# A change to a kernel

A Trainium2 kernel in Tile. Each change is traced through the code before it is run; then its result is given, and at the end why.

## The inputs

From the reference program:

~~~python
D_MODEL = 1024
BATCH = 1
SEQ = 256
DEPTH = 2
PLE_DIM = 256
D_FF = 2816
EPS = 1e-6
ROPE_THETA = 500000.0
ROPE_FRACTION = 4
NEG_BIG = -1e30
A_HEAD_DIM = 64
A_HEADS_PER_GROUP = 4
A_GROUPS = ((128, 1), (512, 4), (2048, 16))
A_HEADS = A_HEADS_PER_GROUP * len(A_GROUPS)
A_WIDTH = A_HEADS * A_HEAD_DIM
A_OUT = A_HEADS_PER_GROUP * A_HEAD_DIM
B_HEADS = 8
B_DK = 128
B_DV = 96
B_QK_WIDTH = B_HEADS * B_DK
B_WIDTH = B_HEADS * B_DV
B_CHUNK = 32
C_HEADS = 6
C_NOPE = 128
C_ROPE = 64
C_V = 128
C_Q_RANK = 384
C_KV_RANK = 256
C_ROPE_THETA = 10000.0
C_WIDTH = C_HEADS * C_V
C_QBLOCK = 128
N_BRANCHES = 3
IN_SIZES = (A_WIDTH, A_WIDTH, A_WIDTH, B_QK_WIDTH, B_QK_WIDTH, B_WIDTH, B_WIDTH, C_Q_RANK, C_KV_RANK, C_ROPE, N_BRANCHES * D_MODEL)
IN_WIDTH = sum(IN_SIZES)
kernel_name = 'hybrid_gated_parallel_mixer_trunk'
F32 = jnp.float32
_drawn_inputs = setup_inputs
def setup_inputs(seed: int = 0) -> dict:
    key = jax.random.key(seed)
    ks = jax.random.split(key, 32)
    L = DEPTH
    D = D_MODEL
    def w(k, shape, fan_in):
        return jax.random.normal(k, shape, F32) * fan_in ** -0.5
    def gain(k, shape):
        return 1.0 + 0.05 * jax.random.normal(k, shape, F32)
    return {
        'x': jax.random.normal(ks[0], (BATCH, SEQ, D), F32),
        'p': jax.random.normal(ks[1], (DEPTH, BATCH, SEQ, PLE_DIM), F32),
        'norm_ffn1': gain(ks[2], (L, D)),
        'w_ffn1_up': w(ks[3], (L, D, 2 * D_FF), D),
        'w_ffn1_down': w(ks[4], (L, D_FF, D), D_FF),
        'norm_mix': gain(ks[5], (L, D)),
        'w_in': w(ks[6], (L, D, IN_WIDTH), D),
        'b_lb_logits': 0.1 * jax.random.normal(ks[7], (L, B_QK_WIDTH), F32),
        'b_gnorm': gain(ks[8], (L, B_DV)),
        'c_q_norm': gain(ks[9], (L, C_Q_RANK)),
        'w_c_qb': w(ks[10], (L, C_Q_RANK, C_HEADS * (C_NOPE + C_ROPE)), C_Q_RANK),
        'c_kv_norm': gain(ks[11], (L, C_KV_RANK)),
        'w_c_kvb': w(ks[12], (L, C_KV_RANK, C_HEADS * (C_NOPE + C_V)), C_KV_RANK),
        'w_branch_a': w(ks[13], (L, A_OUT, D), A_OUT),
        'w_branch_b': w(ks[14], (L, B_WIDTH, D), B_WIDTH),
        'w_branch_c': w(ks[15], (L, C_WIDTH, D), C_WIDTH),
        'w_out': w(ks[16], (L, D, D), D),
        'norm_ffn2': gain(ks[17], (L, D)),
        'w_ffn2_up': w(ks[18], (L, D, 2 * D_FF), D),
        'w_ffn2_down': w(ks[19], (L, D_FF, D), D_FF),
        'norm_ple': gain(ks[20], (L, D)),
        'w_ple_gate': w(ks[21], (L, D, D), D),
        'w_ple_proj': w(ks[22], (L, PLE_DIM, D), PLE_DIM),
        'norm_final': gain(ks[23], (D,)),
    }
def setup_inputs(seed=0):
    import zlib
    import numpy as np
    out = dict(_drawn_inputs(seed))
    spreads = {}
    factors = {'b_gnorm': 2.72,
     'c_q_norm': 8.0,
     'c_kv_norm': 5.975,
     'norm_ple': 4.914,
     'b_lb_logits': 3.3}
    for name, (base, spread) in spreads.items():
        noise = np.random.default_rng([zlib.crc32(name.encode()), seed]).standard_normal(out[name].shape)
        drawn = base * np.exp(spread * noise) if base else spread * noise
        out[name] = jnp.asarray(drawn.astype(out[name].dtype))
    for name, factor in factors.items():
        out[name] = (out[name] * factor).astype(out[name].dtype)
    return out
~~~

## The kernel

This version passes the check below. Parts that the changes do not touch are left out, as marked.

~~~python
import numpy as np
import concourse.bacc as bacc
import concourse.bass as bass
import concourse.tile as tile
from concourse import mybir
from concourse.bass_utils import run_bass_kernel_spmd
F32 = mybir.dt.float32
F32R = mybir.dt.float32r
BF16 = mybir.dt.bfloat16
I32 = mybir.dt.int32
AF = mybir.ActivationFunctionType
OP = mybir.AluOpType
AX = mybir.AxisListType
DM, SEQ, DEPTH, DFF, PLE = 1024, 256, 2, 2816, 256
# ... lines 15 to 17 left out
FB = DFF // 256
OFF_AQ, OFF_BQ, OFF_BF, OFF_BI, OFF_BG, OFF_CQ, OFF_CKV, OFF_GATE = 0, 2304, 3328, 4352, 5120, 5888, 6272, 6592
A_SCALE = 64 ** -0.5
C_SCALE = 192 ** -0.5
INPUTS = ["x", "p", "norm_ffn1", "w_ffn1_up", "w_ffn1_down", "norm_mix", "w_in", "b_lb_logits", "b_gnorm",
          "c_q_norm", "w_c_qb", "c_kv_norm", "w_c_kvb", "w_branch_a", "w_branch_b", "w_branch_c", "w_out",
# ... lines 24 to 31 left out
def shape_consts():
# ... lines 33 to 40 left out
    mask_c = np.where(np.concatenate([d > -999, d >= 0], 1), f(0), f(NEG)).astype(f)
    reset = np.broadcast_to((np.arange(512) % 32 != 0).astype(f), (128, 512))
    cf = np.concatenate([np.eye(128, dtype=f), mask_a, mask_c, reset, rope_consts(16, 500000.0),
                         rope_consts(64, 10000.0)], 1)
# ... lines 45 to 50 stand in the diff
class Build:
    def __init__(self, nc, tc, a, pools):
        self.nc, self.tc, self.a = nc, tc, a
        self.__dict__.update(pools)
    def unit(self, ap, k, n):
        nc = self.nc
        m = k * n
        raw = self.wraw.tile([128, 1024], F32, name="raw")
        nc.sync.dma_start(raw[:, :m].rearrange("p (k n) -> p k n", k=k), ap)
        return self.split_unit(raw, k, n)
    def split_unit(self, raw, k, n):
        nc = self.nc
# ... lines 63 to 70 stand in the diff
    def mm3(self, out, ah, al, bh, bl, start, stop):
        mm = self.nc.tensor.matmul
        mm(out, ah, bh, start=start, stop=False)
        mm(out, ah, bl, start=False, stop=False)
        mm(out, al, bh, start=False, stop=stop)
    def hl(self, h, l, src, gain=None):
        nc = self.nc
        if gain is None:
            nc.scalar.copy(h, src)
            nc.vector.tensor_tensor(l, src, h.bitcast(F32), op=OP.subtract)
        else:
            nc.scalar.activation(h, src, AF.Copy, scale=gain)
            nc.vector.scalar_tensor_tensor(l, src, gain, h.bitcast(F32), op0=OP.mult, op1=OP.subtract)
    def rsqrt(self, out, ss, n, cols):
        nc = self.nc
        ms = self.small.tile([128, cols], F32, name="ms", tag="ms")
        nc.vector.tensor_scalar(ms, ss, 1.0 / n, EPS, op0=OP.mult, op1=OP.add)
        nc.gpsimd.tensor_tensor(out, ms, self.mhalf[:, :cols], op=OP.pow)
    def new_xt(self):
        self.xth = [self.act.tile([128, 8, 128], F32R, name=f"xth{t}", tag=f"xth{t}") for t in range(2)]
        self.xtl = [self.act.tile([128, 8, 128], F32R, name=f"xtl{t}", tag=f"xtl{t}") for t in range(2)]
    def to_xt(self, src, t, half, gcol):
        nc = self.nc
        pt = self.pt.tile([128, 4, 128], F32, name="pt")
        for k in range(4):
            nc.tensor.transpose(pt[:, k, :], src[:, half * 512 + k * 128:half * 512 + (k + 1) * 128], self.ident)
        s = slice(half * 4, half * 4 + 4)
        if gcol is None:
            self.hl(self.xth[t][:, s, :], self.xtl[t][:, s, :], pt)
        else:
            for k in range(4):
                kk = half * 4 + k
                self.hl(self.xth[t][:, kk, :], self.xtl[t][:, kk, :], pt[:, k, :],
                        gain=self.gains[:, gcol + kk:gcol + kk + 1])
    def norm_begin(self, gcol):
        self.gcol = gcol
        if gcol is not None:
# ... lines 108 to 113 stand in the diff
        if self.gcol is not None:
            self.to_xt(self.x[:, t, :], t, half, self.gcol)
        jk = self.tm.tile([128, 512], F32, name="jk", tag="tm")
        nc.scalar.activation(jk, xs, AF.Square, accum_out=self.ss[t][:, half:half + 1])
    def norm_finish(self, t):
        nc = self.nc
        s1 = self.small.tile([128, 1], F32, name="s1", tag="s1")
        nc.vector.tensor_tensor(s1, self.ss[t][:, 0:1], self.ss[t][:, 1:2], op=OP.add)
        self.rsqrt(self.rstd[t], s1, DM, 1)
    def xmm(self, out, t, k, rh, rl, start, stop):
        self.mm3(out, self.xth[t][:, k, :], self.xtl[t][:, k, :], rh, rl, start, stop)
    def ffn(self, wup, wdown, gcol_next, mid=None):
# ... lines 126 to 132 stand in the diff
                    acc[t, half] = self.acc.tile([128, 512], F32, name="acc", tag="acc")
                for f in range(2):
# ... lines 135 to 140 stand in the diff
            for q in range(4):
                raw = self.wraw.tile([128, 1024], F32, name="raw")
                r4 = raw.rearrange("p (k s c) -> p k s c", k=2, s=2)
                for s in range(2):
                    nc.sync.dma_start(r4[:, :, s, :], self.rows(wup, q * 256, 2, s * DFF + b * 256, 256))
                us.append(self.split_unit(raw, 2, 512))
            def up(q, t):
# ... lines 148 to 195 stand in the diff
        nc = self.nc
        pin = self.tm.tile([128, 2, 256], F32, name="pin", tag="tm")
        nc.scalar.dma_start(pin, self.a["p"][i].rearrange("(t p) c -> p t c", p=128))
        pt = self.pt.tile([128, 2, 256], F32, name="pt")
        for t in range(2):
            for k in range(2):
                nc.tensor.transpose(pt[:, k, t * 128:(t + 1) * 128], pin[:, t, k * 128:(k + 1) * 128], self.ident)
        hh = self.fh.tile([128, 2, 256], F32R, name="fh")
        ll = self.fl.tile([128, 2, 256], F32R, name="fl")
        self.hl(hh, ll, pt)
        self.pp = self.act.tile([128, 2, 1024], F32, name="pp", tag="merged")
        for half in range(2):
            u = self.unit(self.rows(self.a["w_ple_proj"][i], 0, 2, half * 512, 512), 2, 512)
            for t in range(2):
                ps = self.pu.tile([128, 512], F32, name="pu")
                for k in range(2):
                    self.mm3(ps, hh[:, k, t * 128:(t + 1) * 128], ll[:, k, t * 128:(t + 1) * 128],
                             u.h[:, k, :], u.l[:, k, :], k == 0, k == 1)
                nc.scalar.copy(self.pp[:, t, half * 512:(half + 1) * 512], ps)
# ... lines 215 to 234 stand in the diff
        for t in range(2):
            for q in range(4):
                for k in range(2):
                    self.xmm(pu[t][:, :n], t, q * 2 + k, us[q].h[:, k, :], us[q].l[:, k, :],
                             q == 0 and k == 0, q == 3 and k == 1)
            evac(t, pu[t][:, :n])
    def tmt(self, name):
        return self.tm.tile([128, 512], F32, name=name, tag="tm")
    def rope(self, v, heads, cs, t, r):
# ... lines 244 to 248 left out
        b = self.tmt("rb")[:, :heads * r].rearrange("p (h r) -> p h r", h=heads)
        nc.vector.tensor_tensor(b[:, :, 0:h], v[:, :, h:r], sn, op=OP.mult)
        nc.vector.tensor_tensor(b[:, :, h:r], v[:, :, 0:h], sp, op=OP.mult)
        nc.vector.tensor_tensor(v[:, :, 0:r], v[:, :, 0:r], cos, op=OP.mult)
        nc.vector.tensor_tensor(v[:, :, 0:r], v[:, :, 0:r], b, op=OP.add)
    def softmax_part(self, P, ps, mask, m, init):
        self.nc.vector.tensor_tensor_reduce(P, ps, mask, 1.0, init, OP.add, OP.max, m)
    def branch_a_in(self, w):
        nc = self.nc
        rstd = self.rstd
        self.aqk = self.ar1.tile([128, 12, 256], F32, name="aqk", tag="ar1a")
        self.av = self.ar1.tile([128, 2, 768], F32, name="av", tag="ar1b")
        def qk(j):
            def f(t, ps):
                tt = self.tmt("aq")
                nc.scalar.activation(tt, ps, AF.Copy, scale=rstd[t])
                self.rope(tt.rearrange("p (h d) -> p h d", h=8), 8, self.rope_a, t, 16)
                pt = self.pt.tile([128, 4, 128], F32, name="pt")
                for k in range(4):
                    nc.tensor.transpose(pt[:, k, :], tt[:, k * 128:(k + 1) * 128], self.ident)
                nc.scalar.copy(self.aqk[:, 4 * j:4 * j + 4, t * 128:(t + 1) * 128], pt)
            return f
        def vv(c0, n):
            def f(t, ps):
                nc.scalar.activation(self.av[:, t, c0:c0 + n], ps, AF.Copy, scale=rstd[t])
# ... lines 274 to 281 stand in the diff
        ya = self.tm.tile([128, 2, 256], F32, name="ya", tag="tm")
        for j in range(4):
            po = self.acc.tile([128, 2, 64], F32, name="po", tag="acc")
            st = self.small.tile([128, 8], F32, name="sta", tag="sta")
            PTs = []
            for n, (qt, kb) in enumerate(((0, 0), (1, 0), (1, 1))):
                ps = self.acc.tile([128, 3, 128], F32, name="psa", tag="acc")
                for g in range(3):
                    h = 4 * g + j
                    r = slice((h % 2) * 64, (h % 2) * 64 + 64)
                    mm(ps[:, g, :], self.aqk[r, h // 2, qt * 128:(qt + 1) * 128],
                       self.aqk[r, 6 + h // 2, kb * 128:(kb + 1) * 128], start=True, stop=True)
                P = self.pp_.tile([128, 384], F32, name="P", tag="P", bufs=3)
                init = NEG if n < 2 else st[:, 1:2]
                self.softmax_part(P, ps.rearrange("p g k -> p (g k)"), self.mask_a[:, 0 if qt == kb else 1, :],
                                  st[:, n:n + 1], init)
                PTs.append(P)
            nc.vector.tensor_scalar(st[:, 3:6], st[:, 0:3], -A_SCALE, None, op0=OP.mult)
            sm = self.small.tile([128, 6], F32, name="sma", tag="sma")
            for n in range(3):
                P = PTs[n]
                b = 3 if n == 0 else 5
                nc.scalar.activation(P, P, AF.Exp, bias=st[:, b:b + 1], scale=A_SCALE, accum_out=sm[:, n:n + 1])
            nc.vector.tensor_tensor(sm[:, 1:2], sm[:, 1:2], sm[:, 2:3], op=OP.add)
            nc.vector.reciprocal(sm[:, 3:5], sm[:, 0:2])
            for n, (qt, kb) in enumerate(((0, 0), (1, 0), (1, 1))):
                pt = self.pt.tile([128, 3, 128], F32, name="pt")
                for g in range(3):
                    nc.tensor.transpose(pt[:, g, :], PTs[n][:, g * 128:(g + 1) * 128], self.ident)
                PT = self.pp_.tile([128, 3, 128], F32, name="PT", tag="PT", bufs=2)
                if n == 1:
                    nc.vector.tensor_copy(PT, pt)
                else:
                    nc.scalar.copy(PT, pt)
                for g in range(3):
                    h = 4 * g + j
                    mm(po[:, qt, :], PT[:, g, :], self.av[:, kb, h * 64:(h + 1) * 64],
                       start=(g == 0 and n < 2), stop=(g == 2 and n != 1))
# ... lines 320 to 325 stand in the diff
                nc.tensor.transpose(pt[:, k, t * 128:(t + 1) * 128], ya[:, t, k * 128:(k + 1) * 128], self.ident)
# ... lines 327 to 346 stand in the diff
                nc.scalar.activation(vB[:, t, :], ps, AF.Copy, scale=rstd[t])
            def ev_g(t, ps):
                nc.scalar.activation(sgB[:, t, :], ps, AF.Silu, scale=rstd[t])
# ... lines 350 to 370 stand in the diff
                for hh in range(2):
                    c = 8 * i + h0 + hh
                    nc.vector.tensor_scalar(lf[:, hh, :], lf[:, hh, :], self.oml[:, c:c + 1], self.lb[:, c:c + 1],
                                            op0=OP.mult, op1=OP.add)
                nc.scalar.activation(lf, lf, AF.Ln)
                cum = lf.rearrange("p h l -> p (h l)")
                nc.vector.tensor_tensor_scan(cum, self.reset, cum, 0.0, OP.mult, OP.add)
                cv = cum.rearrange("p (c l) -> p c l", l=32)
                def e_tile(nm):
                    return self.ar2.tile([128, 512], F32, name=nm, tag=nm)
                e1, e2, e4 = e_tile("e1"), e_tile("e2"), e_tile("e4")
                e3 = cum
                nc.vector.tensor_tensor(e1.rearrange("p (c l) -> p c l", l=32), cv,
                                        cv[:, :, 15:16].to_broadcast([128, 16, 32]), op=OP.subtract)
                nc.vector.tensor_tensor(e4.rearrange("p (c l) -> p c l", l=32),
                                        cv[:, :, 31:32].to_broadcast([128, 16, 32]), cv, op=OP.subtract)
                nc.scalar.activation(e2, e1, AF.Exp, scale=-1.0)
# ... lines 388 to 392 left out
                for hh in range(2):
                    c = 8 * i + h0 + hh
                    s = slice(hh * 256, (hh + 1) * 256)
                    for e in (e2, e4):
                        nc.vector.scalar_tensor_tensor(e[:, s], sgn[pr][:, hh, :], self.oml[:, c:c + 1], e[:, s],
                                                       op0=OP.mult, op1=OP.mult)
                pt = self.pt.tile([128, 512], F32, name="pt")
                for hh in range(2):
                    for t in range(2):
                        nc.tensor.transpose(pt[:, (hh * 2 + t) * 128:(hh * 2 + t + 1) * 128],
                                            qt[t][:, (2 * pr + hh) * 128:(2 * pr + hh + 1) * 128], self.ident)
# ... lines 404 to 408 left out
                at = self.at[pr]
                nc.vector.copy_predicated(at, self.mask_b[:, None, :].to_broadcast([128, 4, 128]), pa)
                pt = self.pt.tile([128, 4, 128], F32, name="pt")
# ... lines 412 to 423 left out
                S = [self.ar2.tile([128, 7, 96], F32, name="S", tag="S", bufs=2) for hh in range(2)]
                for cc in range(7):
                    t, c = divmod(cc, 4)
                    for hh in range(2):
                        u = pU[c][:, hh * 2 + t, :]
                        if cc == 0:
                            nc.scalar.copy(S[hh][:, 0, :], u)
                        else:
                            nc.vector.scalar_tensor_tensor(S[hh][:, cc, :], S[hh][:, cc - 1, :],
                                                           ends[:, hh * 8 + cc:hh * 8 + cc + 1], u,
                                                           op0=OP.mult, op1=OP.add)
                po = self.acc.tile([128, 2, 2, 96], F32, name="pob", tag="acc")
                mm(po.rearrange("p t h d -> p (t h d)"), self.zero[:, 0:128], self.zero, start=True, stop=False,
                   skip_group_check=True)
                for hh in range(2):
                    vc = (2 * pr + hh) * 96
                    for t in range(2):
                        mm(po[:, t, hh, :], at[:, hh * 2 + t, :], vB[:, t, vc:vc + 96], start=False, stop=False,
                           skip_group_check=True)
                    for cc in range(1, 8):
                        t, c = divmod(cc, 4)
                        mm(po[32 * c:32 * c + 32, t, hh, :], e3[:, hh * 256 + cc * 32:hh * 256 + cc * 32 + 32],
                           S[hh][:, cc - 1, :], start=False, stop=(hh == 1 and cc == 7), skip_group_check=True,
                           tile_position=(0, 32 * c))
                sq = self.tmt("sq")
                nc.scalar.activation(sq[:, :384], po.rearrange("p t h d -> p (t h d)"), AF.Square)
                s4 = self.small.tile([128, 4], F32, name="s4", tag="s4")
                nc.vector.tensor_reduce(s4, sq[:, :384].rearrange("p (a d) -> p a d", d=96), axis=AX.X, op=OP.add)
                r4 = self.small.tile([128, 4], F32, name="r4", tag="r4")
                self.rsqrt(r4, s4, 96, 4)
                yv = ybt[:, :, pr * 192:(pr + 1) * 192].rearrange("p t (h d) -> p t h d", h=2)
                nc.vector.tensor_tensor(yv, po, r4.rearrange("p (t h) -> p t h", t=2).unsqueeze(3)
# ... lines 456 to 461 stand in the diff
                    yb.append((self.fh.tile([128, 2, 256], F32R, name="fh"),
                               self.fl.tile([128, 2, 256], F32R, name="fl")))
                pt = self.pt.tile([128, 256], F32, name="pt")
# ... lines 465 to 474 stand in the diff
        qh = [qha[:, 0, :], qha[:, 1, :], qhb[:, 0, :]]
        ql = [qla[:, 0, :], qla[:, 1, :], qlb[:, 0, :]]
        vh = [vh[:, 0, :], vh[:, 1, :]]
        vl = [vl[:, 0, :], vl[:, 1, :]]
        kpeT = self.ar1.tile([128, 256], F32, name="kpeT", tag="kpeT")
        gq, gk = self.g_cq + 3 * i, self.g_ckv + 2 * i
        def norm_t(src, n, gc, dh, dl, t):
            jk = self.tmt("jk")
# ... lines 483 to 486 left out
            nc.vector.tensor_scalar(src, src, r, None, op0=OP.mult)
            pt = self.pt.tile([128, 4, 128], F32, name="pt")
            for k in range(n // 128):
                nc.tensor.transpose(pt[:, k, :], src[:, k * 128:(k + 1) * 128], self.ident)
            for k in range(n // 128):
                s = slice(t * 128, (t + 1) * 128)
                self.hl(dh[k][:, s], dl[k][:, s], pt[:, k, :], gain=self.gains[:, gc + k:gc + k + 1])
        def ev_q(t, ps):
            tt = self.tmt("cq")
            nc.scalar.activation(tt[:, :384], ps, AF.Copy, scale=rstd[t])
            norm_t(tt[:, :384], 384, gq, qh, ql, t)
        def ev_kv(t, ps):
            tt = self.tmt("ckv")
            nc.scalar.activation(tt[:, :320], ps, AF.Copy, scale=rstd[t])
            self.rope(tt[:, 256:320].unsqueeze(1), 1, self.rope_c, t, 64)
            nc.vector.tensor_copy(tt[:, 320:384], tt[:, 256:320])
            pt = self.pt.tile([128, 128], F32, name="pt")
# ... lines 504 to 511 stand in the diff
        knT = self.ar1.tile([128, 6, 256], F32, name="knT", tag="ar1b")
        qpe = [self.tmt("qpe") for t in range(2)]
        for hd in range(6):
            u = self.unit(self.rows(self.a["w_c_qb"][i], 0, 3, hd * 192, 192), 3, 192)
            pu = self.pu.tile([128, 512], F32, name="pu")
            for k in range(3):
                self.mm3(pu[:, 0:256], u.h[:, k, 0:128], u.l[:, k, 0:128], qh[k], ql[k], k == 0, k == 2)
            for t in range(2):
                s = slice(t * 128, (t + 1) * 128)
                for k in range(3):
                    self.mm3(pu[:, 256 + t * 64:320 + t * 64], qh[k][:, s], ql[k][:, s],
                             u.h[:, k, 128:192], u.l[:, k, 128:192], k == 0, k == 2)
            nc.scalar.copy(qnT[:, hd, :], pu[:, 0:256])
            for t in range(2):
                nc.vector.tensor_copy(qpe[t][:, hd * 64:(hd + 1) * 64], pu[:, 256 + t * 64:320 + t * 64])
        qpeT = self.ar1.tile([128, 3, 256], F32, name="qpeT", tag="qpeT")
        for t in range(2):
            self.rope(qpe[t][:, :384].rearrange("p (h d) -> p h d", h=6), 6, self.rope_c, t, 64)
            pt = self.pt.tile([128, 3, 128], F32, name="pt")
# ... lines 531 to 536 stand in the diff
            ul = u.l.rearrange("p k (h s d) -> p k h s d", h=2, s=2)
            pu = self.pu.tile([128, 2, 256], F32, name="pu")
            for hh in range(2):
                for k in range(2):
                    self.mm3(pu[:, hh, :], uh[:, k, hh, 0, :], ul[:, k, hh, 0, :], vh[k], vl[k],
                             k == 0, k == 1)
            nc.scalar.copy(knT[:, 2 * h2:2 * h2 + 2, :], pu)
            pu = self.pu.tile([128, 2, 2, 128], F32, name="pu")
            for t in range(2):
                s = slice(t * 128, (t + 1) * 128)
# ... lines 547 to 553 stand in the diff
            P = self.pp_.tile([128, 384], F32, name="P", tag="P", bufs=3)
            st = self.small.tile([128, 8], F32, name="stc", tag="stc")
            for qt in range(2):
                o = ps[:, qt * 128:128 + qt * 256]
                mm(o, qnT[:, hd, qt * 128:(qt + 1) * 128], knT[:, hd, 0:128 * (qt + 1)], start=True, stop=False)
                mm(o, qpeT[r, hd // 2, qt * 128:(qt + 1) * 128], kpeT[r, 0:128 * (qt + 1)], start=False, stop=True)
                self.softmax_part(P[:, qt * 128:128 + qt * 256], o, self.mask_c[:, 128 - 128 * qt:256],
                                  st[:, qt:qt + 1], NEG)
            nc.vector.tensor_scalar(st[:, 2:4], st[:, 0:2], -C_SCALE, None, op0=OP.mult)
            for qt in range(2):
                s = slice(qt * 128, 128 + qt * 256)
                nc.scalar.activation(P[:, s], P[:, s], AF.Exp, bias=st[:, 2 + qt:3 + qt], scale=C_SCALE,
                                     accum_out=st[:, 4 + qt:5 + qt])
            nc.vector.reciprocal(st[:, 6:8], st[:, 4:6])
            for qt in range(2):
                s = slice(qt * 128, 128 + qt * 256)
                nc.vector.tensor_scalar(P[:, s], P[:, s], st[:, 6 + qt:7 + qt], None, op0=OP.mult)
            pt = self.pt.tile([128, 3, 128], F32, name="pt")
            for n in range(3):
                nc.tensor.transpose(pt[:, n, :], P[:, n * 128:(n + 1) * 128], self.ident)
            PT = self.pp_.tile([128, 3, 128], F32, name="PT", tag="PT", bufs=2)
            nc.scalar.copy(PT, pt)
            po = self.acc.tile([128, 256], F32, name="poc", tag="acc")
            mm(po, vC[:, 0, hd * 128:(hd + 1) * 128], PT[:, 0:2, :].rearrange("p a b -> p (a b)"),
               start=True, stop=False, skip_group_check=True)
            mm(po[:, 128:256], vC[:, 1, hd * 128:(hd + 1) * 128], PT[:, 2, :], start=False, stop=True,
               skip_group_check=True)
# ... lines 581 to 622 stand in the diff
                self.to_xt(self.merged[:, t, :], t, half, None)
# ... lines 624 to 635 stand in the diff
        nc.scalar.dma_start(cf, a["const_f"])
        o = 0
        def take(n):
# ... lines 639 to 641 left out
        self.ident = take(128)
        self.mask_a = take(768).rearrange("p (a k) -> p a k", a=2)
        self.mask_c = take(256)
        self.reset = take(512)
        self.rope_a = take(64).rearrange("p (t s d) -> p t s d", t=2, s=2)
# ... lines 647 to 653 stand in the diff
            n = a[name].shape[0] * a[name].shape[1] // 128
            nc.scalar.dma_start(g[r:r + n, :], a[name].rearrange("l (k p) -> (l k) p", p=128))
            cols[name] = r
            r += n
        pt = self.pt.tile([128, 128], F32, name="pt")
        nc.tensor.transpose(pt[:, :r], g[:r, :], self.ident[:r, :r])
        self.gains = self.const.tile([128, 128], F32, name="gains")
# ... lines 661 to 663 left out
        self.mhalf = self.const.tile([128, 4], F32, name="mhalf")
        nc.vector.memset(self.mhalf, -0.5)
        self.gnorm = self.const.tile([128, 2, 96], F32, name="gnorm")
        bg = a["b_gnorm"]
        nc.gpsimd.dma_start(self.gnorm, bass.AP(tensor=bg.tensor, offset=bg.offset, ap=[[0, 128], [96, 2], [1, 96]]))
        self.at = []
        for n in range(2):
            at = self.const.tile([128, 4, 128], F32, name=f"at{n}")
            nc.vector.memset(at, 0.0)
            self.at.append(at)
        self.zero = self.const.tile([128, 384], BF16, name="zero")
# ... lines 675 to 677 left out
        self.lb = self.const.tile([128, 16], F32, name="lb")
        self.oml = self.const.tile([128, 16], F32, name="oml")
        e = self.const.tile([128, 24], F32, name="lbe")
# ... lines 681 to 683 left out
        tt(e[:, 0:8], l0, m, op=OP.subtract)
        tt(e[:, 8:16], l1, m, op=OP.subtract)
# ... lines 686 to 725 left out
        for n, bufs in POOLS.items():
            pools[n] = es.enter_context(tc.tile_pool(name=n, bufs=bufs))
        for n, bufs in (("pu", 2), ("pt", 2), ("acc", 4)):
# ... lines 729 to 746 left out
~~~

## The check

Each version is built for the chip and then run in the instruction-level simulator with its race detector on. The run must end, and the outputs must be finite and agree with the reference within bounds. A version can fail by a data race, a semaphore race, a deadlock, NaN or inf, wrong values, a read of memory that it has not written, or a refusal by the build. The simulator fills memory that was never written with NaN and refuses most reads of bytes that still belong to an earlier tile. Tile gives a tile its slot at its first write; tiles of one tag take their slots in the order in which the code first writes them, while other ready work may be reordered; a deadlock over slots is found when the kernel is built. The race detector takes semaphore waits and drains, with what follows from them, as order. Queue order serves between TensorE's matmuls and transposes, except in the row-tile case below; on another engine it does not order a compute instruction's write after an earlier compute instruction's read, whatever the distance. It also counts as data races, when nothing orders them, two engines on one PSUM bank and 32-partition quadrant, reads included; two matmuls from different row tiles of one tiling mode into one bank and quadrant; and two Pool instructions in which different Q7 cores both read or both write the same 16 partitions, the cores being counted from each operand's start partition. A wait on an engine's compute instruction covers its earlier compute instructions. Most reads of SBUF or PSUM bytes last written under another tensor's name are refused, padding included.

## Change 1, to the kernel above

~~~diff
--- before.py
+++ after.py
@@ -45,6 +45,7 @@
     mask_b = ((i // 32 == j // 32) & (i <= j)).astype(np.int32)
     return np.ascontiguousarray(cf, dtype=f), np.ascontiguousarray(mask_b)
 CONST_W = 128 + 768 + 256 + 512 + 64 + 256
+SPLIT_AHEAD = 0
 class Unit:
     def __init__(self, h, l):
         self.h, self.l = h, l
@@ -63,8 +64,9 @@
         m = k * n
         h = self.wh.tile([128, 1024], F32R, name="h")
         l = self.wl.tile([128, 1024], F32R, name="l")
-        nc.scalar.copy(h[:, :m], raw[:, :m])
-        nc.vector.tensor_tensor(l[:, :m], raw[:, :m], h[:, :m].bitcast(F32), op=OP.subtract)
+        with self.tc.high_priority(offset=SPLIT_AHEAD):
+            nc.scalar.copy(h[:, :m], raw[:, :m])
+            nc.vector.tensor_tensor(l[:, :m], raw[:, :m], h[:, :m].bitcast(F32), op=OP.subtract)
         return Unit(h[:, :m].rearrange("p (k n) -> p k n", k=k), l[:, :m].rearrange("p (k n) -> p k n", k=k))
     def rows(self, w, r0, k, c0, n):
         return w[r0:r0 + 128 * k, c0:c0 + n].rearrange("(k p) n -> p k n", p=128)
@@ -108,6 +110,16 @@
             self.new_xt()
         self.ss = [self.small.tile([128, 2], F32, name="ss", tag="ss") for t in range(2)]
         self.rstd = [self.small.tile([128, 1], F32, name="rstd", tag="rstd") for t in range(2)]
+    def norm_begin_early(self, gcol):
+        self.next = gcol
+    def norm_after(self, t, half):
+        if half == 0:
+            return
+        if t == 0:
+            self.norm_begin(self.next)
+        for h in range(2):
+            self.norm_half(t, h)
+        self.norm_finish(t)
     def norm_half(self, t, half):
         nc = self.nc
         xs = self.x[:, t, half * 512:(half + 1) * 512]
@@ -126,7 +138,6 @@
         nc = self.nc
         rstd = self.rstd
         acc = {}
-        prev = []
         def down(b, d, hT, t, first, last):
             for half in range(2):
                 if first:
@@ -135,6 +146,24 @@
                     self.mm3(acc[t, half], hT[0][:, f, t * 128:(t + 1) * 128], hT[1][:, f, t * 128:(t + 1) * 128],
                              d[f].h[:, 0, half * 512:(half + 1) * 512], d[f].l[:, 0, half * 512:(half + 1) * 512],
                              first and f == 0, last and f == 1)
+        def down_units(b):
+            return [self.unit(self.rows(wdown, b * 256 + f * 128, 1, 0, 1024), 1, 1024) for f in range(2)]
+        def hid(pu, t):
+            sg = self.tm.tile([128, 256], F32, name="sg", tag="tm")
+            hd = self.tm.tile([128, 256], F32, name="hd", tag="tm")
+            nc.scalar.activation(sg, pu[t][:, 0, :], AF.Silu, scale=rstd[t])
+            nc.vector.scalar_tensor_tensor(hd, pu[t][:, 1, :], rstd[t], sg, op0=OP.mult, op1=OP.mult)
+            return hd
+        def hid_t(pt, hd, t):
+            for f in range(2):
+                nc.tensor.transpose(pt[:, f, t * 128:(t + 1) * 128], hd[:, f * 128:(f + 1) * 128], self.ident)
+        def finish(t):
+            for half in range(2):
+                xs = self.x[:, t, half * 512:(half + 1) * 512]
+                nc.vector.scalar_tensor_tensor(xs, acc[t, half], 0.5, xs, op0=OP.mult, op1=OP.add)
+                self.norm_half(t, half)
+            self.norm_finish(t)
+        prev = None
         for b in range(FB):
             pu = [self.pu.tile([128, 2, 256], F32, name="pu") for t in range(2)]
             us = []
@@ -148,48 +177,50 @@
                 for k in range(2):
                     self.xmm(pu[t].rearrange("p s c -> p (s c)"), t, q * 2 + k, us[q].h[:, k, :], us[q].l[:, k, :],
                              q == 0 and k == 0, q == 3 and k == 1)
-            if b == 0:
+            hh = self.fh.tile([128, 2, 256], F32R, name="fh")
+            ll = self.fl.tile([128, 2, 256], F32R, name="fl")
+            if b in (0, FB - 1):
                 order = [(q, t) for t in range(2) for q in range(4)]
             else:
                 order = [(q, t) for q in range(4) for t in range(2)]
             for q, t in order:
                 up(q, t)
-            d = [self.unit(self.rows(wdown, b * 256 + f * 128, 1, 0, 1024), 1, 1024) for f in range(2)]
-            pt = self.pt.tile([128, 2, 256], F32, name="pt")
-            for t in range(2):
-                sg = self.tm.tile([128, 256], F32, name="sg", tag="tm")
-                hd = self.tm.tile([128, 256], F32, name="hd", tag="tm")
-                nc.scalar.activation(sg, pu[t][:, 0, :], AF.Silu, scale=rstd[t])
-                nc.vector.scalar_tensor_tensor(hd, pu[t][:, 1, :], rstd[t], sg, op0=OP.mult, op1=OP.mult)
-                for f in range(2):
-                    nc.tensor.transpose(pt[:, f, t * 128:(t + 1) * 128], hd[:, f * 128:(f + 1) * 128], self.ident)
-            hh = self.fh.tile([128, 2, 256], F32R, name="fh")
-            ll = self.fl.tile([128, 2, 256], F32R, name="fl")
-            self.hl(hh, ll, pt)
-            prev.append((b, d, (hh, ll)))
-            if b < FB - 1 and len(prev) == 2:
-                pb, pd, ph = prev.pop(0)
+            hds = [hid(pu, t) for t in range(2)]
+            if b < FB - 1:
+                if prev is not None:
+                    d = down_units(b - 1)
+                    for t in range(2):
+                        down(b - 1, d, prev, t, b == 1, False)
+                pt = self.pt.tile([128, 2, 256], F32, name="pt")
                 for t in range(2):
-                    down(pb, pd, ph, t, pb == 0, False)
-        if mid is not None:
-            mid()
-        self.norm_begin(gcol_next)
-        for t in range(2):
-            for pb, pd, ph in prev:
-                down(pb, pd, ph, t, pb == 0, pb == FB - 1)
-            for half in range(2):
-                xs = self.x[:, t, half * 512:(half + 1) * 512]
-                nc.vector.scalar_tensor_tensor(xs, acc[t, half], 0.5, xs, op0=OP.mult, op1=OP.add)
-                self.norm_half(t, half)
-            self.norm_finish(t)
+                    hid_t(pt, hds[t], t)
+                self.hl(hh, ll, pt)
+            else:
+                d0 = down_units(b - 1)
+                if mid is not None:
+                    mid()
+                self.norm_begin(gcol_next)
+                d1 = None
+                for t in range(2):
+                    pt = self.pt.tile([128, 2, 128], F32, name="pt")
+                    for f in range(2):
+                        nc.tensor.transpose(pt[:, f, :], hds[t][:, f * 128:(f + 1) * 128], self.ident)
+                    self.hl(hh[:, :, t * 128:(t + 1) * 128], ll[:, :, t * 128:(t + 1) * 128], pt)
+                    down(b - 1, d0, prev, t, False, False)
+                    d1 = d1 or down_units(b)
+                    down(b, d1, (hh, ll), t, False, True)
+                    finish(t)
+            prev = (hh, ll)
     def square_linear(self, w, consume):
+        xh, xl = self.xth, self.xtl
         for half in range(2):
             us = [self.unit(self.rows(w, q * 256, 2, half * 512, 512), 2, 512) for q in range(4)]
             for t in range(2):
                 ps = self.acc.tile([128, 512], F32, name="sq", tag="acc")
                 for q in range(4):
                     for k in range(2):
-                        self.xmm(ps, t, q * 2 + k, us[q].h[:, k, :], us[q].l[:, k, :],
+                        kk = q * 2 + k
+                        self.mm3(ps, xh[t][:, kk, :], xl[t][:, kk, :], us[q].h[:, k, :], us[q].l[:, k, :],
                                  q == 0 and k == 0, q == 3 and k == 1)
                 consume(t, half, ps)
     def ple_proj(self, i):
@@ -215,20 +246,15 @@
     def ple(self, i, gcol_next):
         nc = self.nc
         rstd, pp = self.rstd, self.pp
-        xth, xtl = self.xth, self.xtl
-        todo = []
         def consume(t, half, ps):
             s = slice(half * 512, (half + 1) * 512)
             g = self.tm.tile([128, 512], F32, name="g", tag="tm")
             nc.scalar.activation(g, ps, AF.Sigmoid, scale=rstd[t])
             nc.vector.tensor_tensor(g, g, pp[:, t, s], op=OP.mult)
             nc.vector.tensor_tensor(self.x[:, t, s], self.x[:, t, s], g, op=OP.add)
+            self.norm_after(t, half)
+        self.norm_begin_early(gcol_next)
         self.square_linear(self.a["w_ple_gate"][i], consume)
-        self.norm_begin(gcol_next)
-        for t in range(2):
-            for half in range(2):
-                self.norm_half(t, half)
-            self.norm_finish(t)
     def proj(self, w, c0, n, evac):
         us = [self.unit(self.rows(w, q * 256, 2, c0, n), 2, n) for q in range(4)]
         pu = [self.pu.tile([128, 512], F32, name="pu") for t in range(2)]
@@ -274,8 +300,11 @@
             return f
         for j in range(3):
             self.proj(w, j * 512, 512, qk(j))
+            yield
         self.proj(w, 1536, 512, vv(0, 512))
+        yield
         self.proj(w, 2048, 256, vv(512, 256))
+        yield
     def branch_a(self):
         nc = self.nc
         mm = nc.tensor.matmul
@@ -320,6 +349,7 @@
             for qt in range(2):
                 nc.vector.tensor_scalar(ya[:, qt, j * 64:(j + 1) * 64], po[:, qt, :], sm[:, 3 + qt:4 + qt], None,
                                         op0=OP.mult)
+            yield
         pt = self.pt.tile([128, 2, 256], F32, name="pt")
         for t in range(2):
             for k in range(2):
@@ -327,20 +357,35 @@
         hh = self.fh.tile([128, 2, 256], F32R, name="fh")
         ll = self.fl.tile([128, 2, 256], F32R, name="fl")
         self.hl(hh, ll, pt)
-        return [(hh, ll)]
-    def branch_b(self, w, i):
-        nc = self.nc
-        mm = nc.tensor.matmul
+        self.ya = [(hh, ll)]
+        yield
+    def branch_b_in(self, w, i, hp):
+        nc = self.nc
         rstd = self.rstd
-        yb = []
-        for hp in range(2):
+        if True:
             ft, qt = {}, {}
             vB = self.ar2.tile([128, 2, 384], F32, name="vB", tag="vB")
             sgB = self.ar2.tile([128, 2, 384], F32, name="sgB", tag="sgB")
-            ybt = self.ar2.tile([128, 2, 384], F32, name="ybt", tag="ybt")
+            sig, sgn = {}, {}
+            self.bst = (qt, sig, sgn, vB, sgB)
+            def ev_f(t, ps):
+                ft[t] = self.tmt("bf")
+                nc.scalar.activation(ft[t], ps, AF.Copy, scale=rstd[t])
+                if t == 0:
+                    return
+                for pr in range(2):
+                    pt = self.pt.tile([128, 2, 256], F32, name="pt")
+                    for hh in range(2):
+                        for t in range(2):
+                            nc.tensor.transpose(pt[:, hh, t * 128:(t + 1) * 128],
+                                                ft[t][:, (2 * pr + hh) * 128:(2 * pr + hh + 1) * 128], self.ident)
+                    sig[pr] = self.ar2.tile([128, 2, 256], F32, name="sig", tag="sig", bufs=2)
+                    sgn[pr] = self.ar2.tile([128, 2, 256], F32, name="sgn", tag="sgn", bufs=2)
+                    nc.scalar.activation(sig[pr], pt, AF.Sigmoid)
+                    nc.scalar.activation(sgn[pr], pt, AF.Sigmoid, scale=-1.0)
             def keep(d, nm):
                 def f(t, ps):
-                    d[t] = self.tmt(nm)
+                    d[t] = self.ar2.tile([128, 512], F32, name=nm, tag=nm, bufs=2)
                     nc.scalar.activation(d[t], ps, AF.Copy, scale=rstd[t])
                 return f
             def ev_v(t, ps):
@@ -350,21 +395,23 @@
                 nc.gpsimd.tensor_tensor(sgB[:, t, :].rearrange("p (h d) -> p h d", h=4),
                                         sgB[:, t, :].rearrange("p (h d) -> p h d", h=4),
                                         self.gnorm[:, i, :].unsqueeze(1).to_broadcast([128, 4, 96]), op=OP.mult)
-            self.proj(w, OFF_BF + 512 * hp, 512, keep(ft, "bf"))
+            self.proj(w, OFF_BF + 512 * hp, 512, ev_f)
+            yield
+            self.proj(w, OFF_BG + 384 * hp, 384, ev_g)
+            yield
             self.proj(w, OFF_BQ + 512 * hp, 512, keep(qt, "bq"))
+            yield
             self.proj(w, OFF_BI + 384 * hp, 384, ev_v)
-            self.proj(w, OFF_BG + 384 * hp, 384, ev_g)
-            sig, sgn = {}, {}
-            for pr in range(2):
-                pt = self.pt.tile([128, 2, 256], F32, name="pt")
-                for hh in range(2):
-                    for t in range(2):
-                        nc.tensor.transpose(pt[:, hh, t * 128:(t + 1) * 128],
-                                            ft[t][:, (2 * pr + hh) * 128:(2 * pr + hh + 1) * 128], self.ident)
-                sig[pr] = self.ar2.tile([128, 2, 256], F32, name="sig", tag="sig", bufs=2)
-                sgn[pr] = self.ar2.tile([128, 2, 256], F32, name="sgn", tag="sgn", bufs=2)
-                nc.scalar.activation(sig[pr], pt, AF.Sigmoid)
-                nc.scalar.activation(sgn[pr], pt, AF.Sigmoid, scale=-1.0)
+            yield
+    def branch_b(self, i, hp):
+        nc = self.nc
+        mm = nc.tensor.matmul
+        if True:
+            qt, sig, sgn, vB, sgB = self.bst
+            ybt = self.ar2.tile([128, 2, 384], F32, name="ybt", tag="ybt")
+            if hp == 0:
+                self.yb = []
+            yb = self.yb
             for pr in range(2):
                 h0 = 4 * hp + 2 * pr
                 lf = sig[pr]
@@ -456,6 +503,7 @@
                                         .to_broadcast([128, 2, 2, 96]), op=OP.mult)
                 nc.vector.tensor_tensor(yv, yv, sgB[:, :, pr * 192:(pr + 1) * 192]
                                         .rearrange("p t (h d) -> p t h d", h=2), op=OP.mult)
+                yield
             for j in range(3):
                 f = 3 * hp + j
                 if f % 2 == 0:
@@ -465,10 +513,9 @@
                 for t in range(2):
                     nc.tensor.transpose(pt[:, t * 128:(t + 1) * 128], ybt[:, t, j * 128:(j + 1) * 128], self.ident)
                 self.hl(yb[-1][0][:, f % 2, :], yb[-1][1][:, f % 2, :], pt)
-        return yb
-    def branch_c(self, w, i):
-        nc = self.nc
-        mm = nc.tensor.matmul
+            yield
+    def branch_c_in(self, w, i):
+        nc = self.nc
         rstd = self.rstd
         vh, vl, qha, qla, qhb, qlb = [self.gt.tile([128, 2, 256], F32R, name=n, tag="gt")
                                       for n in ("ckh", "ckl", "cqh", "cql", "cqh2", "cql2")]
@@ -504,8 +551,10 @@
             nc.tensor.transpose(pt, tt[:, 256:384], self.ident)
             nc.scalar.copy(kpeT[:, t * 128:(t + 1) * 128], pt)
             norm_t(tt[:, :256], 256, gk, vh, vl, t)
+        self.proj(w, OFF_CQ, 384, ev_q)
+        yield
         self.proj(w, OFF_CKV, 320, ev_kv)
-        self.proj(w, OFF_CQ, 384, ev_q)
+        yield
         big = self.ar1.tile([128, 12, 256], F32, name="cbig", tag="ar1a")
         qnT = big[:, 0:6, :]
         vC = big[:, 6:12, :].rearrange("p (t a) b -> p t (a b)", t=2)
@@ -531,6 +580,7 @@
             for k in range(3):
                 nc.tensor.transpose(pt[:, k, :], qpe[t][:, k * 128:(k + 1) * 128], self.ident)
             nc.scalar.copy(qpeT[:, :, t * 128:(t + 1) * 128], pt)
+        yield
         for h2 in range(3):
             u = self.unit(self.rows(self.a["w_c_kvb"][i], 0, 2, h2 * 512, 512), 2, 512)
             uh = u.h.rearrange("p k (h s d) -> p k h s d", h=2, s=2)
@@ -547,7 +597,13 @@
                 for k in range(2):
                     self.mm3(pu[:, t], vh[k][:, s], vl[k][:, s], uh[:, k, :, 1, :], ul[:, k, :, 1, :], k == 0, k == 1)
             nc.vector.tensor_copy(vC[:, :, h2 * 256:(h2 + 1) * 256], pu.rearrange("p t h d -> p t (h d)"))
-        yc = []
+        self.cst = (qnT, knT, qpeT, kpeT, vC)
+        yield
+    def branch_c(self, i):
+        nc = self.nc
+        mm = nc.tensor.matmul
+        qnT, knT, qpeT, kpeT, vC = self.cst
+        yc = self.yc = []
         for hd in range(6):
             r = slice((hd % 2) * 64, (hd % 2) * 64 + 64)
             ps = self.acc.tile([128, 384], F32, name="psc", tag="acc")
@@ -581,42 +637,81 @@
             if hd % 2 == 0:
                 yc.append((self.fh.tile([128, 2, 256], F32R, name="fh"), self.fl.tile([128, 2, 256], F32R, name="fl")))
             self.hl(yc[-1][0][:, hd % 2, :], yc[-1][1][:, hd % 2, :], po)
-        return yc
-    def gated(self, i, br, y, wb):
+            yield
+    def gate(self, i, br, half):
         nc = self.nc
         rstd = self.rstd
+        gt = {}
+        def ev(t, ps):
+            gt[t] = self.gt.tile([128, 512], F32, name="gt", tag="gt")
+            nc.scalar.activation(gt[t], ps, AF.Sigmoid, scale=rstd[t])
+        self.proj(self.a["w_in"][i], OFF_GATE + br * 1024 + half * 512, 512, ev)
+        return gt
+    def gated(self, br, y, wb, half, gt):
+        nc = self.nc
+        us = [self.unit(self.rows(wb, q * 256, 2, half * 512, 512), 2, 512) for q in range(len(y))]
+        for t in range(2):
+            ps = self.pu.tile([128, 512], F32, name="pu")
+            for q, (yh, yl) in enumerate(y):
+                for k in range(2):
+                    s = slice(t * 128, (t + 1) * 128)
+                    self.mm3(ps, yh[:, k, s], yl[:, k, s], us[q].h[:, k, :], us[q].l[:, k, :],
+                             q == 0 and k == 0, q == len(y) - 1 and k == 1)
+            m = self.merged[:, t, half * 512:(half + 1) * 512]
+            if br == 0:
+                nc.vector.tensor_tensor(m, ps, gt[t], op=OP.mult)
+            else:
+                nc.vector.tensor_tensor(gt[t], ps, gt[t], op=OP.mult)
+                nc.vector.tensor_tensor(m, m, gt[t], op=OP.add)
+    def mixer(self, i, gcol_next):
+        nc = self.nc
         w = self.a["w_in"][i]
-        for half in range(2):
-            gt = {}
-            def ev(t, ps):
-                gt[t] = self.gt.tile([128, 512], F32, name="gt", tag="gt")
-                nc.scalar.activation(gt[t], ps, AF.Sigmoid, scale=rstd[t])
-            self.proj(w, OFF_GATE + br * 1024 + half * 512, 512, ev)
-            us = [self.unit(self.rows(wb, q * 256, 2, half * 512, 512), 2, 512) for q in range(len(y))]
-            for t in range(2):
-                ps = self.pu.tile([128, 512], F32, name="pu")
-                for q, (yh, yl) in enumerate(y):
-                    for k in range(2):
-                        s = slice(t * 128, (t + 1) * 128)
-                        self.mm3(ps, yh[:, k, s], yl[:, k, s], us[q].h[:, k, :], us[q].l[:, k, :],
-                                 q == 0 and k == 0, q == len(y) - 1 and k == 1)
-                m = self.merged[:, t, half * 512:(half + 1) * 512]
-                if br == 0:
-                    nc.vector.tensor_tensor(m, ps, gt[t], op=OP.mult)
-                else:
-                    nc.vector.tensor_tensor(gt[t], ps, gt[t], op=OP.mult)
-                    nc.vector.tensor_tensor(m, m, gt[t], op=OP.add)
-    def mixer(self, i, gcol_next):
-        nc = self.nc
-        w = self.a["w_in"][i]
-        self.branch_a_in(w)
-        ya = self.branch_a()
-        yb = self.branch_b(w, i)
-        yc = self.branch_c(w, i)
+        wa, wb, wc = self.a["w_branch_a"][i], self.a["w_branch_b"][i], self.a["w_branch_c"][i]
+        def run(g, n=1):
+            for _ in range(n):
+                next(g, None)
+        bi0, bi1 = self.branch_b_in(w, i, 0), self.branch_b_in(w, i, 1)
+        ai, at = self.branch_a_in(w), self.branch_a()
+        ci, ct = self.branch_c_in(w, i), self.branch_c(i)
+        run(bi0, 4)
+        b0 = self.branch_b(i, 0)
+        run(ai)
+        run(b0)
+        run(ai)
+        run(b0)
+        run(ai)
+        run(b0)
+        run(ai, 3)
+        for _ in range(4):
+            run(bi1)
+            run(at)
+        b1 = self.branch_b(i, 1)
+        run(at)
         self.merged = self.act.tile([128, 2, 1024], F32, name="merged", tag="merged")
-        self.gated(i, 0, ya, self.a["w_branch_a"][i])
-        self.gated(i, 1, yb, self.a["w_branch_b"][i])
-        self.gated(i, 2, yc, self.a["w_branch_c"][i])
+        run(ci)
+        run(b1)
+        run(ci)
+        g = self.gate(i, 0, 0)
+        self.gated(0, self.ya, wa, 0, g)
+        run(b1)
+        g = self.gate(i, 0, 1)
+        self.gated(0, self.ya, wa, 1, g)
+        run(b1)
+        run(ci, 2)
+        g = self.gate(i, 1, 0)
+        run(ct, 1)
+        self.gated(1, self.yb, wb, 0, g)
+        run(ct, 1)
+        g = self.gate(i, 1, 1)
+        run(ct, 1)
+        self.gated(1, self.yb, wb, 1, g)
+        run(ct, 1)
+        g0 = self.gate(i, 2, 0)
+        run(ct, 1)
+        g1 = self.gate(i, 2, 1)
+        run(ct, 2)
+        self.gated(2, self.yc, wc, 0, g0)
+        self.gated(2, self.yc, wc, 1, g1)
         self.new_xt()
         for half in range(2):
             for t in range(2):
@@ -624,12 +719,9 @@
         def consume(t, half, ps):
             xs = self.x[:, t, half * 512:(half + 1) * 512]
             nc.vector.tensor_tensor(xs, xs, ps, op=OP.add)
+            self.norm_after(t, half)
+        self.norm_begin_early(gcol_next)
         self.square_linear(self.a["w_out"][i], consume)
-        self.norm_begin(gcol_next)
-        for t in range(2):
-            for half in range(2):
-                self.norm_half(t, half)
-            self.norm_finish(t)
     def constants(self):
         nc, a = self.nc, self.a
         cf = self.const.tile([128, CONST_W], F32, name="cf")
@@ -647,7 +739,7 @@
         self.rope_c = take(256).rearrange("p (t s d) -> p t s d", t=2, s=2)
         self.mask_b = self.const.tile([128, 128], I32, name="mask_b")
         nc.gpsimd.dma_start(self.mask_b, a["const_i"])
-        g = self.const.tile([128, 128], F32, name="gin")
+        g = self.tmt("gin")[:, :128]
         r = 0
         cols = {}
         for name in ("norm_ffn1", "norm_mix", "norm_ffn2", "norm_ple", "b_lb_logits", "c_q_norm", "c_kv_norm"):
~~~

### Trace

1. The hunks, in order:
   - `SPLIT_AHEAD = 0`, and a priority block around the two split instructions (`wh`, `wl`).
   - `norm_begin_early` and `norm_after`, touching `ss`, `rstd`, `xth*` and `xtl*`.
   - `ffn`: down units are loaded one block later and the last block is split per `t` (`fh`, `fl`, `pt`, `acc`, `tm`).
   - `square_linear` captures `xh, xl`; `ple` norms inside `consume`.
   - `branch_a_in` and `branch_a` become generators.
   - `branch_b` splits in two; `bq` moves from `tm` to `ar2`, `bufs=2`; the sigmoids move into `ev_f`.
   - `branch_c` splits in two, with CQ before CKV.
   - `gated` splits into `gate` (tag `gt`, pool `pu`) and `gated`.
   - `mixer` interleaves all of these.
   - `gin` moves from `const` to `tm`.

2. Split. `h` is written, then `l` reads `raw` and `h`. Operands and engines are unchanged, and the priority offset is 0. Data dependencies still order subtract after copy.

3. `ffn` accumulation, with `FB = 11`. At b=0 `prev is None`, so no down runs. At b=1 `down(0, first=True)` creates four `acc` tiles and starts them. At b=5 `down(4)` has neither flag. At b=10 `down(9,…,False,False)` is followed by `down(10,…,False,True)` for each t. Every block is added once, and `stop` falls on f=1 of block 10. The four accumulators fill the four `acc` buffers, and of the PSUM pools `mid` uses only `pu` and `pt`.

4. Does `norm_begin(gcol_next)` replace `rstd` or `xth` too early in `ffn`? `hid` uses the captured `rstd` and both `hds` are issued earlier. All `up` calls precede `new_xt`. The new `xth0` is first written in `finish(0)`, after the last old reader in code order. This closes.

5. In `square_linear`, half=1, t=0, `consume` ends in `norm_after`, which calls `new_xt`. The t=1 matmuls then read `xh[1]`, the captured old tile. New `xth0` replaces a tile whose last matmul is already issued; new `xth1` comes after t=1. In `ple`, `rstd[1]` is also captured. `norm_half(t, 0)` reads x columns written at half 0. The captures close the hazard.

6. Branch B. `run(bi0, 4)` finishes all four yields before `b0` first reads `self.bst`. `b0` yields three times and is run three times before `bi1` starts. `vB`, `sgB`, `sig`, `sgn` and `bq` are therefore free for hp=1. In `ev_f`, the inner loop rebinding `t` happens after the last use of the argument. For `yb`, hp=0 creates pairs at f=0 and f=2, and hp=1 fills f=3 in `yb[-1]`, then creates f=4. The indices agree.

7. Branches A and C, tags `ar1a` and `ar1b`. `ai` has five yields and gets six runs. `at` gets five runs and sets `self.ya`. `cbig` and `knT` are first written in `ci` steps 3 and 4, after branch A. `self.cst` is set in step 4, before the first `run(ct, 1)`. The old code held one + three + three pairs together, so `fh` and `fl` had at least 7 buffers each; the new order needs no more.

8. Tag `gt`. Branch C takes six tiles: `("ckh", "ckl", "cqh", "cql", "cqh2", "cql2")`. `ci` step 1 writes the four q tiles and step 2 writes `vh` and `vl`. The q tiles are last read by the `w_c_qb` matmuls in step 3, and the v tiles by the `w_c_kvb` matmuls in step 4. The mixer then runs:
   - `run(ci)`, `run(b1)`, `run(ci)`: six live.
   - `g = self.gate(i, 0, 0)`: two more, `gt[0]` and `gt[1]`.
   - `run(ci, 2)`: only here do the six get their last readers.

   This needs eight slots. The old code never needed more than six, because gates came after branch C.

9. Could `ci` step 3 be scheduled ahead of the blocked gate? The gate's `proj` first writes both `pu` tiles, and `("pu", 2)` is the whole supply. With six `gt` slots, `activation(gt[t], ps, AF.Sigmoid…)` waits for a `gt` slot, so both `pu` slots stay held. Step 3 begins with `pu = self.pu.tile([128, 512]…)` and its matmuls need a slot, while those matmuls are what release the q tiles. First writes of one tag keep code order, so step 3's `pu` cannot overtake. The cycle is closed. With seven slots, `gt[0]` is written and `gt[1]` blocks. One `pu` stays held by gate t=1. `gated(0,…)` takes the other for t=0 and evacuates it, then takes it for t=1, whose multiply reads `gt[1]`. Both `pu` are held again.

10. The `POOLS` values are left out, so does space permit eight? Lower bounds per partition in the new version:
    - x 8192, four xt tiles 16384, merged 8192: 32768.
    - `wh` and `wl`: the old tail held four down units plus one of `mid` in code order, so likely five each, 40960; sum 73728.
    - `wraw` at two, 8192; sum 81920.
    - `fh` and `fl` at seven, 28672; sum 110592.
    - constants: cf 7936, at 4096, mask_b 512, gains 512, gnorm 768, zero 768, small ones 240: 14832; sum 125424.
    - ar1: 12288 + 6144 + 1024 + 3072 = 22528; sum 147952.
    - ar2: vB/sgB/ybt 9216, sig/sgn 8192, e tiles 6144, S 5376, bq 4096: 33024; sum 180976.
    - `tm` at four (old ft and qt), 8192; P and PT 7680; sum 196848.
    - `gt` at eight, 16384; sum 213232.

    The Trainium skill's SBUF page gives about 208 KiB usable, 212992 bytes. Eight `gt` slots exceed it by 240 bytes even before `small`. Only a single `wraw` buffer would make room. At six, the sum is 209136 and fits.

11. Does the build refuse for space instead? Growth is bq 4096 less gin 512, or 3584 bytes. At minimum counts with six `gt` it fits, so this is a risk but not shown.

12. `gin` in `tm`: the DMAs fill rows 0 to r before `g[:r, :]` is transposed, under the same tile. No unwritten byte is read.

13. Weighing. Numbers, captures and generator counts hold. The fault is the tag `gt`: eight live tiles where six sufficed, with both `pu` buffers caught in the cycle. The buffer count is unseen, but the byte sum leaves eight little room. The forecast is a slot deadlock found at build, with lack of space as the next candidate.

Verdict before the run: it deadlocks (chance of passing: 23 in 100).

### Result

The version deadlocked.

~~~text
DeadlockException: Deadlock detected!
Tile gt_3731 (needed by I-3732, InstActivation from kernel.py::647) is waiting for a slot of tag 'gt' (without tag= or offset=, a tile's tag is its name) of pool 'gt' (bufs=6); all of that tag's slots are held by ckh_3330, ckl_3331, cqh2_3334, cqh_3332, cql2_3335, cql_3333.
Tile pu_3765 (needed by I-3766, InstMatmult from kernel.py::75) is waiting for a slot of tag 'pu' (without tag= or offset=, a tile's tag is its name) of pool 'pu' (bufs=2); all of that tag's slots are held by pu_3705, pu_3706.
Tile h_3964 (needed by I-3966, InstTensorCopy from kernel.py::68) is waiting for a slot of tag 'h' (without tag= or offset=, a tile's tag is its name) of pool 'wh' (bufs=5); all of that tag's slots are held by h_3761, h_3886, h_3892, h_3898, h_3904.
Tile raw_4116 (needed by I-4117, InstDMACopy from kernel.py::60) is waiting for a slot of tag 'raw' (without tag= or offset=, a tile's tag is its name) of pool 'wraw' (bufs=4); all of that tag's slots are held by raw_3962, raw_4005, raw_4042, raw_4079.
If the tiles on a line above must be live at the same time, raise bufs= for their tag or give some of them another tag.
  line 836, in kernel: build(nc, aps, out)
  line 816, in build: with tile.TileContext(nc) as tc, ExitStack() as es:
~~~

## Trying a fix

Steps 8 and 9 found this. The message's `gt_3731` is gate (0, 0)'s tile; its six holders, `ckh_3330` to `cql_3333`, fill bufs=6. `pu_3765` waits behind `pu_3705` and `pu_3706`. The waits on `h_3964` and `raw_4116` follow. Running `ci` out before that gate frees all six.

~~~diff
--- before.py
+++ after.py
@@ -691,5 +691,5 @@
         run(ci)
         run(b1)
-        run(ci)
+        run(ci, 3)
         g = self.gate(i, 0, 0)
         self.gated(0, self.ya, wa, 0, g)
@@ -698,5 +698,4 @@
         self.gated(0, self.ya, wa, 1, g)
         run(b1)
-        run(ci, 2)
         g = self.gate(i, 1, 0)
         run(ct, 1)
~~~

All readers of the six branch C tiles now precede the first gate in code order. Later at most four gate tiles are live, so six slots suffice, and `pu` drains in order. Branch A is finished before `ar1a` and `ar1b` are reused, and `self.cst` is still set before `ct`. No buffer is added. The unseen space total, 3584 bytes above the passing kernel, and a race in the new interleaving remain the risks, both judged smaller than even. Chance of passing: 74 in 100.

The patched version passed the check.

The run confirms that with branch C's readers ahead of the first gate the six slots suffice and space fits; the patched version was not run on a chip. The patch cures the fault for the check. It gives up the code order that put steps 3 and 4 after branch A's gates and two further runs of `b1`. One more `gt` slot, in the left-out `POOLS`, would be another place; it was not run, and the printed code does not show whether space allows it.

## Why change 1 failed

The deciding rule comes from the check: Tile gives a tile its slot at its first write, and tiles of one tag are first written in code order. Gate (0, 0) cannot empty its two `pu` tiles without a further `gt` slot, and `pu_3765`, the first `pu` tile of `gated`, waits for one of the two. A blocked `pu` tile therefore also holds back every later one, those of the `w_c_qb` matmuls included. Before the change `branch_c` ran to its end before any gate, so the six tiles had their last readers in code order before a seventh was requested.

On a chip. The build stops while the instructions are being ordered, so no program exists and nothing reaches a chip.

The trace in hindsight. Steps 8 and 9 decided it. The case of seven slots in step 9 is not run, and its reasoning is false: the multiply of `gated` for t=0 is the last reader of `gt[0]`, so that slot passes to `gt[1]`, and the gate's second `pu` tile can be emptied. By the printed code seven slots would therefore break this cycle, and step 8's "This needs eight slots" overstates the need by one, and step 13's "eight live tiles" repeats it.

Step 10 had to guess at the left-out `POOLS`. It took "`wraw` at two"; the message gives four, which adds 8192 bytes. Its six-slot sum becomes 217328, which is 4336 above its limit of 212992, yet the patched version passes with these pools. So one of its minimum counts or the limit is wrong, and the claim that eight slots "exceed it by 240 bytes" excludes nothing, nor does step 13's "leaves eight little room". Step 11's "At minimum counts with six `gt` it fits" fails likewise once the message's `wraw` count is used; the pass settles that space suffices. `wh` at five is confirmed.

Step 3's "`mid` uses only `pu` and `pt`" rests on an unprinted call. Step 7's "at least 7 buffers each" is not shown either: in the old code nothing printed keeps the gate and `gated` work on `ya` from running before the first writes of the `yc` pairs, which would free the `ya` pair.

To carry over. When a change moves work in code order, by generators or otherwise, count for each pool tag the tiles written but not yet last read at every new request, and check whether those last readers need a slot, such as one of `pu`, that cannot be freed, or cannot be reached in its tag's order, until the blocked instruction runs.
